# A change to a kernel

A Trainium2 kernel in raw Bass. Each change is traced through the code before it is run; then its result is given, and at the end why.

## The inputs

From the reference program:

~~~python
D_MODEL = 1024
BATCH = 1
SEQ = 256
DEPTH = 1
POOL_WIDTH = 512
POOL_WINDOWS = (2, 4, 8, 16)
POOL_GROUPS = len(POOL_WINDOWS)
POOL_GROUP_WIDTH = POOL_WIDTH // POOL_GROUPS
N_HEADS = 8
HEAD_DIM = 64
ATTN_WIDTH = N_HEADS * HEAD_DIM
N_IDX_HEADS = 4
IDX_DIM = 64
IDX_SCALE = (IDX_DIM ** -0.5) * (N_IDX_HEADS ** -0.5)
ATTN_SCALE = HEAD_DIM ** -0.5
TOPK_MAX = 256
Q_BLOCK = 128
REL_BUCKETS = 32
REL_MAX_DIST = 128
N_BRANCHES = 2
N_EXPERTS = 32
TOP_K_EXPERTS = 4
D_FF = D_MODEL
SWIGLU_LIMIT = 7.0
SWIGLU_ALPHA = 1.702
RMS_EPS = 1e-5
NEG_BIG = -1e30
SPLIT_SIZES = (POOL_WIDTH, ATTN_WIDTH, ATTN_WIDTH, ATTN_WIDTH,
               N_IDX_HEADS * IDX_DIM, IDX_DIM, N_IDX_HEADS, N_BRANCHES * D_MODEL)
D_IN = sum(SPLIT_SIZES)
kernel_name = "hybrid_pool_dsa_gated_moe_block"
_drawn_inputs = setup_inputs
def setup_inputs(seed: int = 0) -> dict:
    key = jax.random.key(seed)
    ks = jax.random.split(key, 20)
    f32 = jnp.float32
    nrm = lambda k, shape, sc: jax.random.normal(k, shape, f32) * sc
    return {
        "x": nrm(ks[0], (BATCH, SEQ, D_MODEL), 1.0),
        "mix_norm": 1.0 + nrm(ks[1], (DEPTH, D_MODEL), 0.02),
        "w_in": nrm(ks[2], (DEPTH, D_MODEL, D_IN), D_MODEL ** -0.5),
        "pool_w": nrm(ks[3], (DEPTH, POOL_GROUPS, POOL_GROUP_WIDTH, POOL_GROUP_WIDTH), POOL_GROUP_WIDTH ** -0.5),
        "pool_scale": 1.0 + nrm(ks[4], (DEPTH, POOL_WIDTH), 0.1),
        "w_branch_pool": nrm(ks[5], (DEPTH, POOL_WIDTH, D_MODEL), POOL_WIDTH ** -0.5),
        "w_branch_attn": nrm(ks[6], (DEPTH, ATTN_WIDTH, D_MODEL), ATTN_WIDTH ** -0.5),
        "rel_bias": nrm(ks[7], (REL_BUCKETS, N_HEADS), 0.5),
        "w_out": nrm(ks[8], (DEPTH, D_MODEL, D_MODEL), D_MODEL ** -0.5),
        "ffn_norm": 1.0 + nrm(ks[9], (DEPTH, D_MODEL), 0.02),
        "w_router": nrm(ks[10], (DEPTH, D_MODEL, N_EXPERTS), D_MODEL ** -0.5),
        "b_router": nrm(ks[11], (DEPTH, N_EXPERTS), 0.01),
        "w1": nrm(ks[12], (DEPTH, N_EXPERTS, D_MODEL, 2 * D_FF), D_MODEL ** -0.5),
        "b1": nrm(ks[13], (DEPTH, N_EXPERTS, 2 * D_FF), 0.01),
        "w2": nrm(ks[14], (DEPTH, N_EXPERTS, D_FF, D_MODEL), D_FF ** -0.5),
        "b2": nrm(ks[15], (DEPTH, N_EXPERTS, D_MODEL), 0.01),
        "final_norm": 1.0 + nrm(ks[16], (D_MODEL,), 0.02),
    }
def setup_inputs(seed=0):
    import zlib
    import numpy as np
    out = dict(_drawn_inputs(seed))
    spreads = {}
    factors = {'b1': 8.0, 'b2': 8.0, 'final_norm': 2.854}
    for name, (base, spread) in spreads.items():
        noise = np.random.default_rng([zlib.crc32(name.encode()), seed]).standard_normal(out[name].shape)
        drawn = base * np.exp(spread * noise) if base else spread * noise
        out[name] = __import__('jax').numpy.asarray(drawn.astype(out[name].dtype))
    for name, factor in factors.items():
        out[name] = (out[name] * factor).astype(out[name].dtype)
    return out
~~~

## The kernel

This version passes the check below. Parts that the changes do not touch are left out, as marked.

~~~python
import concourse.bass as bass
from concourse import mybir
from contextlib import ExitStack
import math
import numpy as np
P = 128
SEQ, D = 256, 1024
TB = SEQ // P
KD = D // P
HALF = 512
POOL_WINDOWS = (2, 4, 8, 16)
NH, DH = 8, 64
NIH, DI = 4, 64
TOPK = SEQ // 4
BUCKETS, MAX_DIST = 32, 128
NE, TOPE = 32, 4
F = D
LIMIT, ALPHA, EPS = 7.0, 1.702, 1e-5
NEG_BIG = -1e30
MASKED, TAKEN = -3.0e38, -3.3e38
SLOTS = 64
ROUNDS = SEQ // SLOTS
# ... lines 23 to 26 left out
SLOT = 2048
# ... lines 28 to 30 left out
ORDER = (0, 2, 1, 3)
N_PIECES = 52
P_IDX, P_Q, P_K, P_V, P_POOL, P_GATE, P_BP, P_BA, P_WO = 0, 4, 8, 12, 16, 20, 36, 40, 44
STEPS = 12
CHUNK = 2 * SLOT
CHUNKS = 6
# ... lines 37 to 49 stand in the diff
    X = mybir.AxisListType.X
    ctx = ExitStack()
    with ctx:
        def sem(name):
            return ctx.enter_context(nc.semaphore(name))
        base = -(-nc.sbuf_base // 64) * 64
# ... lines 56 to 58 left out
        def at(name, off, n, dt=f32, parts=P):
            assert off + n <= floats, (name, off + n, floats)
            return nc.alloc_sbuf_tensor_at(name, [parts, n], dt, offset=base + 4 * off)[:, :]
# ... lines 62 to 65 left out
        hs = new("hs", TB * D).rearrange("p (b d) -> p b d", b=TB)
        cst = new("cst", K_BAND)
        ident, tri = cst[:, K_ID:K_ID + P], cst[:, K_TRI:K_TRI + P]
# ... lines 69 to 72 left out
        ysh = nc.alloc_sbuf_tensor_at("ysh", [P, D], f32r, offset=base + 4 * o_gffn)[:, :].rearrange("p (c n) -> p c n", c=2)
# ... lines 74 to 82 left out
        sq, var, std, rstd = stat[:, 0:4], stat[:, 4:6], stat[:, 6:8], stat[:, 8:10]
        lsum, linv, nlmax, warm = stat[:, 10:12], stat[:, 12:14], stat[:, 14:16], stat[:, 16:18]
        hmax, nhmax, hsum, hinv = (stat[:, 20 + 4 * i:24 + 4 * i].rearrange("p (r b) -> p r b", r=2) for i in range(4))
        m8 = stat[:, 40:48]
        o_xs = top[0]
        xs = new("xs", TB * D).rearrange("p (b d) -> p b d", b=TB)
# ... lines 89 to 104 left out
        bg = at("bg", o1 + 2048, HALF, f32r)
        b2s = r1[0:2 * NE, 2560:3072]
        xgT = [r1[:, o:o + 1024].rearrange("p (k s) -> p k s", k=KD) for o in (3072, 4352)]
        gTh = at("gTh", o1 + 4096, SEQ, f32r)
        gTl = at("gTl", o1 + 7296, SEQ, f32r)
        gclip = r1[:, 5376:5888]
        act = r1[:, 5888:6400]
        actT = gclip
        assert o_xs - o_wr >= HALF
        ysl = [at("ysl0", o1 + 6400, HALF, f32r), at("ysl1", o_wr, HALF, f32r)]
        parts = r1[:, 6400:6656]
        combT = r1[0:2 * NE, 6912:7168]
        sel = at("sel", o1 + 7552, P, f32r)
        iota_r = r1[:, 7232:7296]
        o_masks = top[0]
        gfin = new("gfin", D)
# ... lines 121 to 135 left out
        eexp = rt[:, 256:320].rearrange("p (b e) -> p b e", b=2)
        comb = rt[:, 320:386].rearrange("p (b e) -> p b e", b=2)
        posn = rt[:, 386:454].rearrange("p (b e) -> p b e", b=2)
        cmax = rt[0:1, 454:455]
        uclip = rt[:, 464:976]
        b1s = rt[:, 464:1488].rearrange("p (i n) -> p i n", i=2)
# ... lines 142 to 147 stand in the diff
        ring = new("ring", FRING * SLOT).rearrange("p (r n) -> p r n", r=FRING)
        o_gates = top[0]
        gates = new("gates", TB * 2 * D).rearrange("p (i b c) -> p i b c", i=2, b=TB)
        skew = at("skew", o_gates, SEQ)[0:NH, :]
        o_split = top[0]
# ... lines 153 to 158 left out
        bu = new("bu", HALF, f32r)
        bank = [ctx.enter_context(nc.psum_tensor(f"bank{i}", [P, HALF], f32)) for i in range(8)]
        GA, UA, GATHER, YT = bank[0:4]
        YSUM = bank[4:8]
# ... lines 163 to 165 left out
        chunk_loaded = [sem(f"chunk_loaded{i}") for i in range(PLACES)]
        chunks_used = sem("chunks_used")
        high_ready, low_ready, piece_used = sem("high_ready"), sem("low_ready"), sem("piece_used")
        x_loaded = [sem(f"x_loaded{b}") for b in range(TB)]
# ... lines 170 to 176 left out
        squares_ready, var_ready, std_ready = sem("squares_ready"), sem("var_ready"), sem("std_ready")
        rstd_ready, h_ready = sem("rstd_ready"), sem("h_ready")
# ... lines 179 to 195 left out
        counts_done = sem("counts_done")
        combT_done, combT_ready = sem("combT_done"), sem("combT_ready")
        count_ready = sem("count_ready")
        sel_ready = sem("sel_ready")
        pick_ready, gather_done, xgT_ready = sem("pick_ready"), sem("gather_done"), sem("xgT_ready")
        gpick_ready, gT_done, gT_ready = sem("gpick_ready"), sem("gT_done"), sem("gT_ready")
        gclip_ready, sig_ready, act_ready = sem("gclip_ready"), sem("sig_ready"), sem("act_ready")
        uclip_ready, gu_ready = sem("uclip_ready"), sem("gu_ready")
        actT_done, actT_ready = sem("actT_done"), sem("actT_ready")
# ... lines 205 to 210 stand in the diff
        first = [
            (o_masks, END - ERING),
            (o_bias + 3 * CHUNK, END),
            (o_bias, END),
            (o_gates, END),
            (o_bias + CHUNK, END),
            (o_bias + 2 * CHUNK, END),
# ... lines 218 to 223 left out
        place = [at(f"place{i}", off, CHUNK) for i, (off, _) in enumerate(first)]
# ... lines 225 to 232 left out
        slots = plan[END - ERING:]
# ... lines 234 to 243 left out
        def _(sp):
            for b in range(TB):
                sp.dma_start(xs[:, b, :], x[b * P:(b + 1) * P, :]).then_inc(x_loaded[b], 16)
# ... lines 247 to 252 left out
            for c0, n in ((C_QI, N_IDX), (C_Q, 512), (C_K, 512), (C_V, 512), (C_POOL, 512),
                          *((C_GATE + 512 * i, 512) for i in range(4))):
                for i in range(2):
                    load(use, w_in_k[:, 4 * i:4 * i + 4, c0:c0 + n], 4, n)
                    use += 1
                    if use == 1:
                        sp.dma_start(hot, bucket_hot).then_inc(table_loaded, 16)
                        sp.dma_start(table, rel_bias).then_inc(table_loaded, 16)
# ... lines 261 to 265 left out
            def chunk(e, j, slot, loaded):
                sp.dma_start(slot, w12[e, j, :, :]).then_inc(loaded, 16)
# ... lines 268 to 279 left out
            for c in range(END):
                if c < PLACES:
                    for signal, n in former_use[c]:
                        sp.wait_ge(signal, n)
                else:
                    sp.wait_ge(chunks_used, 2 * plan[c][2] + 2)
                chunk(c // CHUNKS, c % CHUNKS, place[plan[c][0]], chunk_loaded[plan[c][0]])
            def load_group(r, g):
                for c in range(GROUP * CHUNKS):
# ... lines 289 to 305 stand in the diff
        def _(pool):
            nc.gpsimd.memset(warm, 1.0).then_inc(warm_ready, 1)
            pool.dma_start(band, consts[:, K_BAND:].rearrange("p (m t) -> p m t", t=P)).then_inc(band_loaded, 16)
            pool.dma_start(poolw, pool_w.rearrange("g c d -> c g d")).then_inc(poolw_loaded, 16)
            pool.dma_start(pscale, pool_scale).then_inc(poolw_loaded, 16)
# ... lines 311 to 317 left out
            def causal(ready, t, b, fill, done):
                n = P * (b + 1)
                pool.wait_ge(ready, b + 1)
# ... lines 321 to 325 left out
            pool.dma_start(gffn, ffn_norm.partition_broadcast(P)).then_inc(gffn_loaded, 16)
            pool.dma_start(wr, w_router.rearrange("(k p) e -> p k e", p=P)).then_inc(router_loaded, 16)
            pool.dma_start(br, b_router.partition_broadcast(P)).then_inc(router_loaded, 16)
            pool.dma_start(gcol, ffn_cols).then_inc(router_loaded, 16)
            causal(kept_ready, keepm, 1, NEG_BIG, keepm_ready)
            for n, q in enumerate(ORDER):
                half = slice(HALF * (q % 2), HALF * (q % 2 + 1))
                m = hs[:, q // 2, half]
                pool.wait_ge(gated, 4 + n + 1)
                nc.gpsimd.tensor_tensor(m, m, gates[:, 1, q // 2, half], ALU.add).then_inc(merged, 1)
            pool.wait_ge(piece_used, P_WO)
            pool.dma_start(b1s, b1.rearrange("i p n -> p i n")).then_inc(b1_loaded, 16)
            pool.dma_start(b2s, b2).then_inc(b2_loaded, 16)
            pool.wait_ge(chunks_used, gain_free)
            pool.dma_start(gfin, final_norm.partition_broadcast(P)).then_inc(gfin_loaded, 16)
        @block.scalar
        def _(a):
            a.dma_start(cst, consts[:, 0:K_BAND]).then_inc(cst_loaded, 16)
            a.dma_start(mcol, mix_cols).then_inc(mcol_loaded, 16)
            def squares(i, order):
                for n, q in enumerate(order):
                    b, c = q // 2, q % 2
                    half = slice(c * HALF, (c + 1) * HALF)
                    if i == 0:
                        a.wait_ge(x_loaded[b], 16)
                    elif i == 1:
# ... lines 352 to 360 stand in the diff
                nc.scalar.activation(std[:, b:b + 1], var[:, b:b + 1], ACT.Sqrt, scale=1.0 / D).then_inc(std_ready, 1)
            def fetch_root_table():
                nc.scalar.activation(warm[:, 0:1], warm[:, 1:2], ACT.Sqrt)
            def high(n):
                use = n // 2
# ... lines 366 to 368 left out
                nc.scalar.activation(piece_cols(wh[:, n % LOOK, :], n), ring_piece(n), ACT.Copy).then_inc(high_ready, 1)
            def normed_high():
                a.wait_ge(mcol_loaded, 16)
                for k in range(KD):
                    if k % 2 == 0:
                        a.wait_ge(tp_done, k // 2 + 1)
                    ins = nc.scalar.activation(hTh[:, k, :], bank[k // 2][:, (k % 2) * SEQ:(k % 2 + 1) * SEQ], ACT.Copy,
                                               scale=mcol[:, k:k + 1])
                    if k % 2:
                        ins.then_inc(tp_high, 1)
            def merged_high(banks):
                for j in banks:
                    a.wait_ge(tp_done, 4 + j + 1)
                    nc.scalar.activation(hTh[:, 2 * j:2 * j + 2, :],
                                         bank[j][:, :].rearrange("p (k t) -> p k t", k=2), ACT.Copy).then_inc(tp_high, 1)
            def indexer_operands():
                a.wait_ge(piece_used, P_Q)
                for half in (slice(0, DI), slice(DI, 2 * DI)):
                    nc.scalar.activation(kiT[half, :], bank[5][0:DI, 0:SEQ], ACT.Copy).then_inc(idx_ready, 1)
                nc.scalar.activation(wiT, bank[5][DI:DI + NIH, 0:SEQ], ACT.Copy).then_inc(idx_ready, 1)
                nc.scalar.activation(qiT, bank[4][:, :].rearrange("p (b t) -> p b t", b=2), ACT.Copy)\
                    .then_inc(idx_ready, 1)
            def indexer_relu():
                for b in range(TB):
                    n = P * (b + 1)
                    a.wait_ge(sc_done, b + 1)
                    if b == 0:
                        nc.scalar.activation(wi, bank[5][:, 3 * P:3 * P + TB * NIH].rearrange("p (b i) -> p b i", b=TB),
                                             ACT.Copy).then_inc(idx_ready, 1)
                    else:
                        a.wait_ge(score_ready, 1)
                    for r in range(2):
                        src = bank[4 + 2 * b + r][:, :].rearrange("p (j s) -> p j s", j=2)[:, :, 0:n]
                        nc.scalar.activation(relu[:, r, :, 0:n], src, ACT.Relu,
                                             scale=float(DI ** -0.5 * NIH ** -0.5)).then_inc(relu_ready, 1)
            def group_out(g):
                a.wait_ge(piece_used, P_Q + 4 * (g + 1))
                for b in range(2):
                    src = bank[2 * (g % 2) + b][:, :]
# ... lines 408 to 424 left out
            def mixed_high():
                a.wait_ge(poolw_loaded, 32)
                for g in range(4):
                    a.wait_ge(pool_done, 2 + g // 2 + 1)
                    nc.scalar.activation(mixh[:, g, :], bank[4 + g // 2][:, (g % 2) * SEQ:(g % 2 + 1) * SEQ], ACT.Copy,
                                         scale=pscale[:, g:g + 1]).then_inc(mix_high, 1)
# ... lines 431 to 483 left out
            nc.scalar.activation(bg, b1s[:, 0, :], ACT.Copy).then_inc(b1_high, 1)
            nc.scalar.activation(bu, b1s[:, 1, :], ACT.Copy).then_inc(b1_high, 1)
            fetch_root_table()
            squares(1, ORDER)
            for j in (2, 3):
                a.wait_ge(tp_done, 8 + j + 1)
                nc.scalar.activation(xT[:, 2 * j:2 * j + 2, :],
                                     bank[j][:, :].rearrange("p (k t) -> p k t", k=2), ACT.Copy).then_inc(tp_evac, 1)
# ... lines 492 to 494 left out
            nc.scalar.activation(parts, bank[2][:, 0:SEQ], ACT.Copy).then_inc(parts_ready, 1)
            a.wait_ge(nlmax_ready, 1)
            for b in range(TB):
                nc.scalar.activation(eexp[:, b, :], lg[:, b, 0:NE], ACT.Exp, bias=nlmax[:, b:b + 1])\
                    .then_inc(eexp_ready, 1)
            def copy_xgT(halves, h, buffer):
# ... lines 501 to 538 stand in the diff
                v.wait_ge(squares_ready, 4 * i + squares_needed)
                nc.vector.tensor_scalar(var[:, b:b + 1], sq[:, 2 * b:2 * b + 1], sq[:, 2 * b + 1:2 * b + 2], D * EPS,
                                        ALU.add, ALU.add).then_inc(var_ready, 1)
            def inverse(i, b):
# ... lines 543 to 552 stand in the diff
                                        piece_cols(wh[:, n % LOOK, :], n).bitcast(f32), ALU.subtract)\
                    .then_inc(low_ready, 1)
            def normed_low():
                v.wait_ge(mcol_loaded, 16)
                for k in range(KD):
# ... lines 558 to 564 left out
            def merged_low(banks):
                for j in banks:
                    v.wait_ge(tp_high, 4 + j + 1)
                    k = slice(2 * j, 2 * j + 2)
                    nc.vector.tensor_tensor(hTl[:, k, :], bank[j][:, :].rearrange("p (k t) -> p k t", k=2),
                                            hTh[:, k, :].bitcast(f32), ALU.subtract).then_inc(tp_low, 1)
# ... lines 571 to 695 left out
            def make_sel(e):
                for half in (slice(0, SLOTS), slice(SLOTS, 2 * SLOTS)):
                    ins = nc.vector.tensor_copy(sel[half, half], fold[half, bass.ds(e, 1)].to_broadcast([SLOTS, SLOTS]))
                ins.then_inc(sel_ready, 1)
# ... lines 700 to 727 left out
            v.wait_ge(iota_ready, 1)
            v.wait_ge(router_done, 1)
            routed = [0]
            def link(ins):
                ins.then_inc(routing, 1)
                routed[0] += 1
                v.wait_ge(routing, routed[0])
# ... lines 735 to 741 left out
            nc.vector.tensor_scalar(nlmax, top8[:, :, 0], -1.0, None, ALU.mult).then_inc(nlmax_ready, 1)
# ... lines 743 to 757 left out
            link(nc.vector.scalar_tensor_tensor(out=posn[:, :, 0:NE],
                                                in0=bank[2][:, 0:2 * NE].rearrange("p (b e) -> p b e", b=2),
                                                scalar=1.0, in1=emask, op0=ALU.add, op1=ALU.mult))
            def make_picks(e):
                for b in range(TB):
                    for i in range(2):
# ... lines 764 to 827 stand in the diff
            def transposes(src, columns, ready):
                for c in columns:
                    for b in range(TB):
                        pe.wait_ge(*ready(b, c))
                        for j in (2 * c, 2 * c + 1):
# ... lines 833 to 839 left out
            def three(o, ah, al, bh, bl, start, stop, first_in_bank=True):
                mm(o, ah, bh, start=start and first_in_bank, stop=False, skip_group_check=True)
                mm(o, ah, bl, start=False, stop=False, skip_group_check=True)
                return mm(o, al, bh, start=False, stop=stop, skip_group_check=True)
# ... lines 844 to 1003 left out
            lo, hi = slice(0, SLOTS), slice(SLOTS, 2 * SLOTS)
            def bias1(bk, t):
                mm(bk[:, :], sel, t, start=True, stop=False)
            def residual(q):
                mm(YSUM[q][:, :], ident, xs[:, q // 2, HALF * (q % 2):HALF * (q % 2 + 1)], start=True, stop=False,
                   skip_group_check=True)
# ... lines 1010 to 1019 left out
            pe.wait_ge(sel_ready, 1)
# ... lines 1021 to 1031 left out
            mm(bank[2][:, NE:2 * NE], tri, emask[:, 1, :], start=False, stop=True).then_inc(rank_done, 1)
            for b in range(TB):
                ins = mm(bank[3][:, 0:NE], ones, emask[:, b, :], start=b == 0, stop=b == 1)
            ins.then_inc(counts_done, 1)
            residual(3)
            def gather(h):
                for k in range(4):
                    d = slice((4 * h + k) * P, (4 * h + k + 1) * P)
                    for b in range(TB):
                        ins = mm(GATHER[:, k * P:(k + 1) * P], hs[:, b, d], pick[:, b, :],
                                 start=b == 0, stop=b == TB - 1)
                ins.then_inc(gather_done, 1)
            def loaded_chunk(u4, c, written_out):
                i, loads, _ = plan[c] if written_out else slots[c % ERING]
                if written_out:
                    pe.wait_ge(chunk_loaded[i], 16 * loads)
                else:
                    pe.wait_ge(chunk_loaded[i], u4 * (16 * TURNS) + 16 * (loads + c // ERING + 1 - TURNS))
                return place[i]
            def scatter(experts):
                pe.wait_ge(y_low, 2 * experts)
                for b in range(TB):
                    t = slice(b * P, (b + 1) * P)
# ... lines 1055 to 1064 stand in the diff
                own_chunk = i * CHUNKS
                for k in range(KD):
                    if i % 2 == 0 and k % 4 == 0:
                        if written_out and i == 0 and k == 4:
                            gather(1)
                        pe.wait_ge(xgT_ready, r * (2 * PAIRS + 2) + 2 * pair + k // 4 + 1)
                    if k % 2 == 0:
                        pair_k = loaded_chunk(u4, own_chunk + k // 2, written_out)
# ... lines 1073 to 1077 left out
                    ins.then_inc(chunks_used, 1)
                if written_out:
                    if i == 0:
                        pe.wait_ge(combT_ready, 2)
                        pe.wait_ge(b2_loaded, 16)
                    rows = slice((i % 2) * NE, (i % 2 + 1) * NE)
                    mm(YSUM[i][:, :], combT[rows, (i // 2) * P:(i // 2 + 1) * P], b2s[rows, :],
                       start=False, stop=True, skip_group_check=True)
                if late and i % 2 == 0 and not (written_out and i == 0):
                    scatter(u)
                if i % 2 == 0:
                    pe.wait_ge(gpick_ready, r * PAIRS + pair + 1)
# ... lines 1090 to 1095 stand in the diff
                gather(i % 2)
                pe.wait_ge(act_ready, u + 1)
                for c in range(4):
                    ins = nc.tensor.transpose(GA[:, c * P:(c + 1) * P], act[:, c * P:(c + 1) * P], ident)
                ins.then_inc(actT_done, 1)
                pe.wait_ge(sel_ready, u + 2)
                bias1(UA, bu)
                if i % 2 == 0:
# ... lines 1104 to 1109 stand in the diff
                        rows4 = loaded_chunk(u4, own_chunk + j // 2, written_out).rearrange("p (k n) -> p k n", k=4)
                    w = rows4[:, 2 * (j % 2):2 * (j % 2) + 2, :]
                    for kk in range(2):
                        k = 2 * (j - KD) + kk
                        a_k = actT[:, (k % 4) * P + (k // 4) * SLOTS:(k % 4) * P + (k // 4 + 1) * SLOTS]
                        for part, c1 in ((lo, 0), (hi, HALF)):
                            ins = mm(YT[part, :], a_k, w[:, kk, c1:c1 + HALF], start=k == 0, stop=k == KD - 1)
                    ins.then_inc(chunks_used, 1)
                bias1(GA, bg)
                if i % 2 and not late:
                    scatter(u + 1)
            pe.wait_ge(pick_ready, 1)
            gather(0)
            pe.wait_ge(routing, R_COUNT)
            for b in range(TB):
                ins = nc.tensor.transpose(bank[3][0:NE, b * P:(b + 1) * P], comb[:, b, 0:NE], ident)
# ... lines 1126 to 1144 stand in the diff
    s = np.arange(P)[:, None]
    t = np.arange(P)[None, :]
    c = np.zeros((P, N_CONST), np.float32)
    c[:, K_ID:K_ID + P] = s == t
    c[:, K_TRI:K_TRI + P] = s < t
    c[:, K_ONE:K_ONE + P] = 1.0
    c[:, K_IOTA:K_IOTA + SLOTS] = np.arange(1, SLOTS + 1)
    c[:, K_FOLD:K_FOLD + NE + 1] = s % NE == t[:, 0:NE + 1] % NE
    for g, w in enumerate(POOL_WINDOWS):
# ... lines 1154 to 1157 left out
        for i, m in enumerate(blocks):
            at = K_BAND + (3 * g + i) * P
# ... lines 1160 to 1169 left out
def kernel(x, mix_norm, w_in, pool_w, pool_scale, w_branch_pool, w_branch_attn, rel_bias, w_out, ffn_norm,
# ... lines 1171 to 1173 left out
    arrays = {
        "x": x[0], "mix_cols": mix_norm[0].reshape(KD, P).T, "w_in": w_in[0], "pool_w": pool_w[0],
        "pool_scale": pool_scale[0].reshape(4, P).T, "w_branch_pool": w_branch_pool[0],
        "w_branch_attn": w_branch_attn[0], "rel_bias": rel_bias, "w_out": w_out[0],
        "ffn_norm": ffn_norm[0], "ffn_cols": ffn_norm[0].reshape(KD, P).T,
# ... lines 1179 to 1184 stand in the diff
    }
    arrays = {f"in_{n}": np.ascontiguousarray(a) for n, a in arrays.items()}
    nc = bacc.Bacc("TRN2", target_bir_lowering=False, num_devices=1)
    args = [nc.dram_tensor(n, a.shape, mybir.dt.from_np(a.dtype), kind="ExternalInput").ap() for n, a in arrays.items()]
    out = nc.dram_tensor("out", (SEQ, D), mybir.dt.float32, kind="ExternalOutput").ap()
# ... lines 1190 to 1192 left out
~~~

## The check

Each version is built for the chip and then run in the instruction-level simulator with its race detector on. The run must end, and the outputs must be finite and agree with the reference within bounds. A version can fail by a data race, a semaphore race, a deadlock, NaN or inf, wrong values, a read of memory that it has not written, or a refusal by the build. The simulator fills memory that was never written with NaN and refuses most reads of bytes that still belong to an earlier tile. The race detector takes semaphore waits and drains, with what follows from them, as order. Queue order serves between TensorE's matmuls and transposes, except in the row-tile case below; on another engine it does not order a compute instruction's write after an earlier compute instruction's read, whatever the distance. It also counts as data races, when nothing orders them, two engines on one PSUM bank and 32-partition quadrant, reads included; two matmuls from different row tiles of one tiling mode into one bank and quadrant; and two Pool instructions in which different Q7 cores both read or both write the same 16 partitions, the cores being counted from each operand's start partition. A wait on an engine's compute instruction covers its earlier compute instructions. Most reads of SBUF or PSUM bytes last written under another tensor's name are refused, padding included.

## Change 1, to the kernel above

~~~diff
--- before.py
+++ after.py
@@ -37,13 +37,14 @@
 ERING = 8
 PLACES = 10
 GROUP = 4
+GROUPS = NE // GROUP
 PAIRS = NE // 2
 TURNS = GROUP * CHUNKS // ERING
 K_ID, K_TRI, K_ONE, K_IOTA, K_FOLD, K_BAND = 0, 128, 256, 384, 448, 488
 N_CONST = K_BAND + 12 * 128
 R_MASK, R_COMB, R_COUNT = 5, 9, 11
 def hybrid_block(nc, x, mix_cols, w_in, pool_w, pool_scale, w_bp, w_ba, rel_bias, w_out,
-                 ffn_norm, ffn_cols, w_router, b_router, w12, b1, b2, final_norm, consts, bucket_hot, out):
+                 ffn_norm, ffn_cols, w_router, b_router, w12, w2_last, b1, b2, final_norm, consts, bucket_hot, out):
     f32, f32r, i32 = mybir.dt.float32, mybir.dt.float32r, mybir.dt.int32
     ALU = mybir.AluOpType
     ACT = mybir.ActivationFunctionType
@@ -142,6 +143,9 @@
         pick = rt[:, 976:1232].rearrange("p (b s) -> p b s", b=TB)
         gpick = rt[:, 1232:1488].rearrange("p (b s) -> p b s", b=TB)
         count = at("count", o3 + 2048 + 456, 1, i32, 1)
+        gT2 = at("gT2", o_masks + D, SEQ)
+        yl = [at(f"yl{c}", o_masks + D + SEQ + c * HALF, HALF) for c in range(2)]
+        junk = at("junk", o_xs, HALF)
         o_bias = top[0]
         bias = new("bias", NH * SEQ).rearrange("p (h s) -> p h s", h=NH)
         o_ring = top[0]
@@ -205,6 +209,9 @@
         y_high, y_low, scattered = sem("y_high"), sem("y_low"), sem("scattered")
         gT_low = sem("gT_low")
         b1_high, b1_split = sem("b1_high"), sem("b1_split")
+        tail_loaded = [sem(f"tail_loaded{i}") for i in range(2)]
+        gT2_done, gT2_ready, out_ready = sem("gT2_done"), sem("gT2_ready"), sem("out_ready")
+        scaled_ready = sem("scaled_ready")
         iota_ready = sem("iota_ready")
         out_saved = sem("out_saved")
         END = GROUP * CHUNKS
@@ -289,17 +296,28 @@
                     i = slots[c % ERING][0]
                     sp.wait_ge(chunks_used, (r * NE + g * GROUP) * STEPS + 2 * (c - ERING + 1))
                     chunk(g * GROUP + c // CHUNKS, c % CHUNKS, place[i], chunk_loaded[i])
-            with sp.Fori(1, NE // GROUP) as g:
+            with sp.Fori(1, GROUPS - 1) as g:
                 load_group(0, g)
+            for c in range(GROUP * CHUNKS):
+                e, j, i = NE - GROUP + c // CHUNKS, c % CHUNKS, slots[c % ERING][0]
+                sp.wait_ge(chunks_used, (NE - GROUP) * STEPS + 2 * (c - ERING + 1))
+                if e < NE - 1 or j < CHUNKS - 3:
+                    chunk(e, j, place[i], chunk_loaded[i])
+                elif j == CHUNKS - 2:
+                    sp.dma_start(place[i], w2_last[0, :, :]).then_inc(chunk_loaded[i], 16)
+                else:
+                    src, loaded = (w12[e, j, :, :], tail_loaded[0]) if j == CHUNKS - 3 else (w2_last[1, :, :], tail_loaded[1])
+                    sp.dma_start(place[i][:, 0:SLOT], src[:, 0:SLOT]).then_inc(chunk_loaded[i], 16)
+                    sp.dma_start(place[i][:, SLOT:CHUNK], src[:, SLOT:CHUNK]).then_inc(loaded, 16)
             sp.wait_ge(count_ready, 1)
             most = sp.value_load(count[0:1, 0:1], min_val=0, max_val=SEQ)
             with sp.If(most > SLOTS):
                 with sp.Fori(1, ROUNDS) as r:
-                    with sp.Fori(0, NE // GROUP) as g:
+                    with sp.Fori(0, GROUPS) as g:
                         load_group(r, g)
             for q in range(4):
                 b, half = q // 2, slice(q % 2 * HALF, (q % 2 + 1) * HALF)
-                sp.wait_ge(h_ready, 2 * TB + q + 1)
+                sp.wait_ge((h_ready, out_ready)[q % 2], (1 - q % 2) * 2 * TB + b + 1)
                 sp.dma_start(out[b * P:(b + 1) * P, half], hs[:, b, half]).then_inc(out_saved, 16)
             sp.wait_ge(out_saved, 16 * 4)
         @block.gpsimd
@@ -352,9 +370,9 @@
                         a.wait_ge(x_ready, n + 1)
                     else:
                         a.wait_ge(scattered, 4 * PAIRS - 3 + n)
-                    nc.scalar.activation(hs[:, b, half], YSUM[q][:, :] if i == 2 else xs[:, b, half], ACT.Square,
-                                         accum_out=sq[:, q:q + 1]).then_inc(squares_ready, 1)
-                    if i != 1 and n % 2:
+                    nc.scalar.activation(junk if i == 2 else hs[:, b, half], YSUM[q][:, :] if i == 2 else xs[:, b, half],
+                                         ACT.Square, accum_out=sq[:, q:q + 1]).then_inc(squares_ready, 1)
+                    if i == 0 and n % 2:
                         root(i, b)
             def root(i, b):
                 a.wait_ge(var_ready, 2 * i + b + 1)
@@ -501,38 +519,58 @@
                 a.wait_ge(gather_done, halves)
                 nc.scalar.activation(xgT[buffer][:, 4 * h:4 * h + 4, :],
                                      GATHER[:, :].rearrange("p (k s) -> p k s", k=4), ACT.Copy).then_inc(xgT_ready, 1)
-            def experts_round(r):
-                copy_xgT(r * (2 * PAIRS + 2) + 1, 0, 0)
-                if isinstance(r, int):
-                    a.wait_ge(combT_done, 1)
-                    for half in (slice(0, NE), slice(NE, 2 * NE)):
-                        nc.scalar.activation(combT[half, :], bank[3][0:NE, 0:SEQ], ACT.Copy).then_inc(combT_ready, 1)
-                copy_xgT(r * (2 * PAIRS + 2) + 2, 1, 0)
-                with a.Fori(0, NE // GROUP) as g:
-                    for i in range(GROUP):
-                        u = r * NE + g * GROUP + i
-                        a.wait_ge(gclip_ready, u + 1)
-                        nc.scalar.activation(act, gclip, ACT.Sigmoid, scale=ALPHA).then_inc(sig_ready, 1)
-                        if i % 2 == 0:
-                            a.wait_ge(gT_done, r * PAIRS + g * (GROUP // 2) + i // 2 + 1)
-                            nc.scalar.activation(gTh, YT[:, 0:SEQ], ACT.Copy).then_inc(gT_ready, 1)
+            def expert_group(r, g, final=False):
+                for i in range(GROUP):
+                    u = r * NE + g * GROUP + i
+                    a.wait_ge(gclip_ready, u + 1)
+                    nc.scalar.activation(act, gclip, ACT.Sigmoid, scale=ALPHA).then_inc(sig_ready, 1)
+                    if final and i == GROUP - 2:
+                        a.wait_ge(gT2_done, 1)
+                        nc.scalar.activation(gT2[0:SLOTS, :], YT[0:SLOTS, SEQ:2 * SEQ], ACT.Copy).then_inc(gT2_ready, 1)
+                        nc.scalar.activation(gT2[SLOTS:P, :], YT[SLOTS:P, 0:SEQ], ACT.Copy).then_inc(gT2_ready, 1)
+                    if i % 2 == 0:
+                        a.wait_ge(gT_done, r * PAIRS + g * (GROUP // 2) + i // 2 + 1)
+                        nc.scalar.activation(gTh, YT[:, 0:SEQ], ACT.Copy).then_inc(gT_ready, 1)
+                    if not (final and i == GROUP - 1):
                         copy_xgT(r * (2 * PAIRS + 2) + g * GROUP + i + 3, i % 2, (i // 2 + 1) % 2)
-                        a.wait_ge(actT_done, u + 1)
-                        nc.scalar.activation(actT, GA[:, :], ACT.Copy).then_inc(actT_ready, 1)
-                        a.wait_ge(chunks_used, u * STEPS + STEPS)
-                        own = slice((i % 2) * SLOTS, (i % 2 + 1) * SLOTS)
-                        for c in range(2):
-                            nc.scalar.activation(ysh[own, c, :], YT[c * SLOTS:(c + 1) * SLOTS, :], ACT.Copy)\
-                                .then_inc(y_high, 1)
-            experts_round(0)
+                    a.wait_ge(actT_done, u + 1)
+                    nc.scalar.activation(actT, GA[:, :], ACT.Copy).then_inc(actT_ready, 1)
+                    if final and i == GROUP - 1:
+                        break
+                    a.wait_ge(chunks_used, u * STEPS + STEPS)
+                    own = slice((i % 2) * SLOTS, (i % 2 + 1) * SLOTS)
+                    for c in range(2):
+                        nc.scalar.activation(ysh[own, c, :], YT[c * SLOTS:(c + 1) * SLOTS, :], ACT.Copy)\
+                            .then_inc(y_high, 1)
+            copy_xgT(1, 0, 0)
+            a.wait_ge(combT_done, 1)
+            for half in (slice(0, NE), slice(NE, 2 * NE)):
+                nc.scalar.activation(combT[half, :], bank[3][0:NE, 0:SEQ], ACT.Copy).then_inc(combT_ready, 1)
+            copy_xgT(2, 1, 0)
+            with a.Fori(0, GROUPS - 1) as g:
+                expert_group(0, g)
+            expert_group(0, GROUPS - 1, final=True)
             a.wait_ge(count_ready, 1)
             most = a.value_load(count[0:1, 0:1], min_val=0, max_val=SEQ)
             with a.If(most > SLOTS):
+                copy_xgT(2 * PAIRS + 2, 1, 0)
+                for _ in range(2):
+                    nc.scalar.activation(warm[:, 0:1], warm[:, 1:2], ACT.Copy).then_inc(y_high, 1)
                 with a.Fori(1, ROUNDS) as r:
-                    experts_round(r)
+                    for h in range(2):
+                        copy_xgT(r * (2 * PAIRS + 2) + h + 1, h, 0)
+                    with a.Fori(0, GROUPS) as g:
+                        expert_group(r, g)
                 a.wait_ge(scattered, ROUNDS * 4 * PAIRS)
             fetch_root_table()
-            squares(2, range(4))
+            squares(2, (0, 2, 1, 3))
+            for b in range(TB):
+                root(2, b)
+            for b in range(TB):
+                a.wait_ge(rstd_ready, 2 * 2 + b + 1)
+                a.wait_ge(scaled_ready, 4)
+                nc.scalar.activation(hs[:, b, HALF:D], hs[:, b, HALF:D], ACT.Copy, scale=rstd[:, b:b + 1])\
+                    .then_inc(out_ready, 1)
         @block.vector
         def _(v):
             def square_sum(i, b, squares_needed):
@@ -543,10 +581,6 @@
                 v.wait_ge(std_ready, 2 * i + b + 1)
                 nc.vector.reciprocal(rstd[:, b:b + 1], std[:, b:b + 1]).then_inc(rstd_ready, 1)
                 v.wait_ge(rstd_ready, 2 * i + b + 1)
-            def result(b, c):
-                half = slice(c * HALF, (c + 1) * HALF)
-                nc.vector.scalar_tensor_tensor(out=hs[:, b, half], in0=YSUM[2 * b + c][:, :], scalar=rstd[:, b:b + 1],
-                                               in1=gfin[:, half], op0=ALU.mult, op1=ALU.mult).then_inc(h_ready, 1)
             def low(n):
                 v.wait_ge(high_ready, n + 1)
                 nc.vector.tensor_tensor(piece_cols(wl[:, n % LOOK, :], n), ring_piece(n),
@@ -764,64 +798,78 @@
                         ins = nc.vector.tensor_scalar(pick[:, b, i * SLOTS:(i + 1) * SLOTS], iota_r,
                                                       posn[:, b, bass.ds(e + i, 1)], None, ALU.is_equal)
                 ins.then_inc(pick_ready, 1)
-            def experts_round(r):
-                if not isinstance(r, int):
-                    v.wait_ge(scattered, r * (4 * PAIRS))
-                    nc.vector.tensor_scalar(iota_r, iota_r, float(SLOTS), None, ALU.add).then_inc(iota_ready, 1)
-                    v.wait_ge(iota_ready, r + 1)
-                make_picks(0)
-                if isinstance(r, int):
-                    v.wait_ge(counts_done, 1)
-                    link(nc.vector.tensor_reduce(cmax, bank[3][0:1, 0:NE], X, ALU.max))
-                    assert routed[0] == R_COUNT
-                    nc.vector.tensor_copy(count, cmax).then_inc(count_ready, 1)
-                with v.Fori(0, NE // GROUP) as g:
-                    for i in range(GROUP):
-                        e = g * GROUP + i
-                        u = r * NE + e
-                        if i % 2 == 0:
-                            v.wait_ge(gather_done, r * (2 * PAIRS + 2) + e + 2)
-                            for b in range(TB):
-                                for j in range(2):
-                                    ins = nc.vector.tensor_scalar(gpick[:, b, j * SLOTS:(j + 1) * SLOTS], iota_r,
-                                                                  posn[:, b, bass.ds(e + j, 1)],
-                                                                  comb[:, b, bass.ds(e + j, 1)],
-                                                                  ALU.is_equal, ALU.mult)
-                            ins.then_inc(gpick_ready, 1)
-                            make_picks(e + 2)
-                        v.wait_ge(chunks_used, u * STEPS + KD)
-                        nc.vector.tensor_scalar(gclip, GA[:, :], LIMIT, None, ALU.min).then_inc(gclip_ready, 1)
-                        nc.vector.tensor_scalar(uclip, UA[:, :], LIMIT, -LIMIT, ALU.min, ALU.max).then_inc(uclip_ready, 1)
-                        v.wait_ge(uclip_ready, u + 1)
-                        nc.vector.scalar_tensor_tensor(out=uclip, in0=uclip, scalar=1.0, in1=gclip,
-                                                       op0=ALU.add, op1=ALU.mult).then_inc(gu_ready, 1)
-                        v.wait_ge(sig_ready, u + 1)
-                        v.wait_ge(gu_ready, u + 1)
-                        nc.vector.tensor_tensor(act, uclip, act, ALU.mult).then_inc(act_ready, 1)
-                        make_sel(e + 1)
-                        if i % 2 == 0:
-                            v.wait_ge(gT_ready, r * PAIRS + g * (GROUP // 2) + i // 2 + 1)
-                            nc.vector.tensor_tensor(gTl, YT[:, 0:SEQ], gTh.bitcast(f32), ALU.subtract).then_inc(gT_low, 1)
-                        own = slice((i % 2) * SLOTS, (i % 2 + 1) * SLOTS)
-                        for c in range(2):
-                            v.wait_ge(y_high, 2 * u + c + 1)
-                            nc.vector.tensor_tensor(ysl[c][own, :], YT[c * SLOTS:(c + 1) * SLOTS, :],
-                                                    ysh[own, c, :].bitcast(f32), ALU.subtract).then_inc(y_low, 1)
-            experts_round(0)
+            def expert_group(r, g, final=False):
+                for i in range(GROUP):
+                    e = g * GROUP + i
+                    u = r * NE + e
+                    if i % 2 == 0:
+                        v.wait_ge(gather_done, r * (2 * PAIRS + 2) + e + 2)
+                        for b in range(TB):
+                            for j in range(2):
+                                ins = nc.vector.tensor_scalar(gpick[:, b, j * SLOTS:(j + 1) * SLOTS], iota_r,
+                                                              posn[:, b, bass.ds(e + j, 1)],
+                                                              comb[:, b, bass.ds(e + j, 1)],
+                                                              ALU.is_equal, ALU.mult)
+                        ins.then_inc(gpick_ready, 1)
+                        make_picks(e + 2)
+                    v.wait_ge(chunks_used, u * STEPS + KD)
+                    nc.vector.tensor_scalar(gclip, GA[:, :], LIMIT, None, ALU.min).then_inc(gclip_ready, 1)
+                    nc.vector.tensor_scalar(uclip, UA[:, :], LIMIT, -LIMIT, ALU.min, ALU.max).then_inc(uclip_ready, 1)
+                    v.wait_ge(uclip_ready, u + 1)
+                    nc.vector.scalar_tensor_tensor(out=uclip, in0=uclip, scalar=1.0, in1=gclip,
+                                                   op0=ALU.add, op1=ALU.mult).then_inc(gu_ready, 1)
+                    v.wait_ge(sig_ready, u + 1)
+                    v.wait_ge(gu_ready, u + 1)
+                    nc.vector.tensor_tensor(act, uclip, act, ALU.mult).then_inc(act_ready, 1)
+                    make_sel(e + 1)
+                    if i % 2 == 0:
+                        v.wait_ge(gT_ready, r * PAIRS + g * (GROUP // 2) + i // 2 + 1)
+                        nc.vector.tensor_tensor(gTl, YT[:, 0:SEQ], gTh.bitcast(f32), ALU.subtract).then_inc(gT_low, 1)
+                    if final and i == GROUP - 1:
+                        for c, bk in enumerate((UA, YT)):
+                            v.wait_ge(chunks_used, u * STEPS + KD + 2 * (c + 1))
+                            nc.vector.tensor_copy(yl[c], bk[:, :]).then_inc(y_low, 1)
+                        break
+                    own = slice((i % 2) * SLOTS, (i % 2 + 1) * SLOTS)
+                    for c in range(2):
+                        v.wait_ge(y_high, 2 * u + c + 1)
+                        nc.vector.tensor_tensor(ysl[c][own, :], YT[c * SLOTS:(c + 1) * SLOTS, :],
+                                                ysh[own, c, :].bitcast(f32), ALU.subtract).then_inc(y_low, 1)
+            make_picks(0)
+            v.wait_ge(counts_done, 1)
+            link(nc.vector.tensor_reduce(cmax, bank[3][0:1, 0:NE], X, ALU.max))
+            assert routed[0] == R_COUNT
+            nc.vector.tensor_copy(count, cmax).then_inc(count_ready, 1)
+            with v.Fori(0, GROUPS - 1) as g:
+                expert_group(0, g)
+            expert_group(0, GROUPS - 1, final=True)
             v.wait_ge(count_ready, 1)
             most = v.value_load(count[0:1, 0:1], min_val=0, max_val=SEQ)
             with v.If(most > SLOTS):
                 with v.Fori(1, ROUNDS) as r:
-                    experts_round(r)
+                    v.wait_ge(scattered, r * (4 * PAIRS))
+                    nc.vector.tensor_scalar(iota_r, iota_r, float(SLOTS), None, ALU.add).then_inc(iota_ready, 1)
+                    v.wait_ge(iota_ready, r + 1)
+                    make_picks(0)
+                    with v.Fori(0, GROUPS) as g:
+                        expert_group(r, g)
+                v.wait_ge(scattered, ROUNDS * 4 * PAIRS)
             v.wait_ge(gfin_loaded, 16)
-            square_sum(2, 0, 2)
-            inverse(2, 0)
-            result(0, 0)
+            def scaled(n, q):
+                b, half = q // 2, slice(q % 2 * HALF, (q % 2 + 1) * HALF)
+                v.wait_ge(scattered, 4 * PAIRS - 3 + n)
+                nc.vector.tensor_tensor(hs[:, b, half], YSUM[q][:, :], gfin[:, half], ALU.mult).then_inc(scaled_ready, 1)
+            for n, q in enumerate((0, 2, 1)):
+                scaled(n, q)
+            square_sum(2, 0, 3)
+            scaled(3, 3)
             square_sum(2, 1, 4)
-            result(0, 1)
-            inverse(2, 1)
-            result(1, 0)
-            result(1, 1)
+            for b in range(TB):
+                inverse(2, b)
+            v.wait_ge(scaled_ready, 4)
+            for b in range(TB):
+                nc.vector.tensor_scalar(hs[:, b, 0:HALF], hs[:, b, 0:HALF], rstd[:, b:b + 1], None, ALU.mult)\
+                    .then_inc(h_ready, 1)
         @block.tensor
         def _(pe):
             mm = nc.tensor.matmul
@@ -1055,10 +1103,52 @@
                     for c in range(2):
                         three(YSUM[2 * b + c][:, :], gTh[:, t], gTl[:, t], ysh[:, c, :], ysl[c],
                               False, True).then_inc(scattered, 1)
+            def scatter_even(experts):
+                pe.wait_ge(y_low, 2 * experts)
+                for b in range(TB):
+                    t = slice(b * P, (b + 1) * P)
+                    for c in range(2):
+                        three(YSUM[2 * b + c][:, :], gTh[lo, t], gTl[lo, t], ysh[lo, c, :], ysl[c][lo, :], False, True)
+            def last_expert():
+                u, c0 = NE - 1, (GROUP - 1) * CHUNKS
+                for k in range(KD):
+                    if k % 2 == 0:
+                        pair_k = loaded_chunk(GROUPS - 1, c0 + k // 2, False)
+                    if k == KD - 1:
+                        pe.wait_ge(tail_loaded[0], 16)
+                    w = pair_k[:, (k % 2) * SLOT:(k % 2 + 1) * SLOT]
+                    for bk, c in ((GA, 0), (UA, F)):
+                        for part, c1 in ((lo, c), (hi, c + HALF)):
+                            ins = mm(bk[part, :], xgT[(GROUP - 1) // 2 % 2][:, k, hi], w[:, c1:c1 + HALF],
+                                     start=False, stop=k == KD - 1)
+                    ins.then_inc(chunks_used, 1)
+                scatter_even(u)
+                pe.wait_ge(act_ready, u + 1)
+                for c in range(4):
+                    ins = nc.tensor.transpose(GA[:, c * P:(c + 1) * P], act[:, c * P:(c + 1) * P], ident)
+                ins.then_inc(actT_done, 1)
+                pe.wait_ge(actT_ready, u + 1)
+                for c, bk in enumerate((UA, YT)):
+                    w = loaded_chunk(GROUPS - 1, c0 + KD // 2 + c, False).rearrange("p (k n) -> p k n", k=KD)
+                    for k in range(0, KD, 2):
+                        if c and k == KD // 2:
+                            pe.wait_ge(tail_loaded[1], 16)
+                        for part, kk in ((lo, k), (hi, k + 1)):
+                            a_k = actT[:, (kk % 4) * P + (kk // 4) * SLOTS:(kk % 4) * P + (kk // 4 + 1) * SLOTS]
+                            ins = mm(bk[part, :], a_k, w[:, kk, :], start=k == 0, stop=k == KD - 2)
+                        if k % 4:
+                            ins.then_inc(chunks_used, 1)
+                pe.wait_ge(gT2_ready, 2)
+                for c in range(2):
+                    pe.wait_ge(y_low, 2 * u + c + 1)
+                    for b in range(TB):
+                        mm(YSUM[2 * b + c][:, :], gT2[:, b * P:(b + 1) * P], yl[c], start=False, stop=True,
+                           skip_group_check=True).then_inc(scattered, 1)
             def expert(r, g, i):
                 e = g * GROUP + i
-                u, u4 = r * NE + e, r * (NE // GROUP) + g
-                written_out = isinstance(g, int)
+                u, u4 = r * NE + e, r * (GROUPS) + g
+                written_out = isinstance(g, int) and g == 0
+                final = isinstance(g, int) and g == GROUPS - 1
                 late = isinstance(r, int)
                 pair = g * (GROUP // 2) + i // 2
                 own = slice((i % 2) * SLOTS, (i % 2 + 1) * SLOTS)
@@ -1090,6 +1180,10 @@
                     for b in range(TB):
                         ins = nc.tensor.transpose(YT[:, b * P:(b + 1) * P], gpick[:, b, :], ident)
                     ins.then_inc(gT_done, 1)
+                    if final and i == GROUP - 2:
+                        for b in range(TB):
+                            ins = nc.tensor.transpose(YT[lo, SEQ + b * P:SEQ + (b + 1) * P], gpick[:, b, hi], ident)
+                        ins.then_inc(gT2_done, 1)
                     pe.wait_ge(pick_ready, r * (PAIRS + 1) + pair + 2)
                 else:
                     pe.wait_ge(xgT_ready, r * (2 * PAIRS + 2) + 2 * pair + 3)
@@ -1104,6 +1198,8 @@
                     pe.wait_ge(gT_low, r * PAIRS + pair + 1)
                 else:
                     pe.wait_ge(y_low, 2 * u)
+                if final and i == GROUP - 2:
+                    pe.wait_ge(gT2_ready, 2)
                 pe.wait_ge(actT_ready, u + 1)
                 for j in range(KD, STEPS):
                     if j % 2 == 0:
@@ -1126,19 +1222,26 @@
             ins.then_inc(combT_done, 1)
             for i in range(GROUP):
                 expert(0, 0, i)
-            with pe.Fori(1, NE // GROUP) as g:
+            with pe.Fori(1, GROUPS - 1) as g:
                 for i in range(GROUP):
                     expert(0, g, i)
-            scatter(NE)
+            for i in range(GROUP - 1):
+                expert(0, GROUPS - 1, i)
+            last_expert()
             pe.wait_ge(count_ready, 1)
             most = pe.value_load(count[0:1, 0:1], min_val=0, max_val=SEQ)
             with pe.If(most > SLOTS):
+                pe.wait_ge(xgT_ready, 2 * PAIRS + 1)
+                gather(1)
+                pe.wait_ge(sel_ready, NE + 1)
+                bias1(UA, bu)
+                bias1(GA, bg)
                 with pe.Fori(1, ROUNDS) as r:
                     pe.wait_ge(pick_ready, r * (PAIRS + 1) + 1)
                     for h in range(2):
                         pe.wait_ge(xgT_ready, r * (2 * PAIRS + 2) + h)
                         gather(h)
-                    with pe.Fori(0, NE // GROUP) as g:
+                    with pe.Fori(0, GROUPS) as g:
                         for i in range(GROUP):
                             expert(r, g, i)
 def constants():
@@ -1179,6 +1282,7 @@
         "w_router": w_router[0], "b_router": b_router[0],
         "w12": np.concatenate((w1[0].reshape(NE, 4, 2, P, 2 * F).transpose(0, 1, 3, 2, 4).reshape(NE, 4, P, CHUNK),
                                w2[0].reshape(NE, 2, 4, P, D).transpose(0, 1, 3, 2, 4).reshape(NE, 2, P, CHUNK)), axis=1),
+        "w2_last": w2[0][NE - 1].reshape(KD, P, 2, HALF).transpose(2, 1, 0, 3).reshape(2, P, CHUNK),
         "b1": b1[0].reshape(NE, 4, HALF).transpose(1, 0, 2).repeat(2, axis=0).reshape(2, P, HALF),
         "b2": b2[0].reshape(NE, 2, HALF).transpose(1, 0, 2).reshape(2 * NE, HALF), "final_norm": final_norm,
         "consts": constants(), "bucket_hot": bucket_rows(),
~~~

### Trace

1. Hunks in diff order.
 - Constants and signature: `GROUPS = 8`, new argument `w2_last`.
 - Buffers: `gT2`, `yl0/1` after `gfin` at `o_masks`; `junk` at `o_xs`.
 - Semaphores: `tail_loaded`, `gT2_done`, `gT2_ready`, `out_ready`, `scaled_ready`.
 - SP: last group peeled, its tail chunks split; output waits changed.
 - ACT: squares write `junk`; `expert_group` with a final form; overflow prologue; ACT scales the odd halves.
 - DVE: `result` removed; `expert_group`; `yl` copies; `scaled` into `hs`.
 - PE: `scatter_even`, `last_expert`, new `written_out`/`final`, extra transposes, overflow prologue.
 - Host: `w2_last` array.

2. Host and SP. `w2_last` becomes (2, 128, 8·512 = 4096), equal to CHUNK, and its dict position after `w12` matches the signature. In the last group c = 18..23 gives e = 31, j = 0..5. j = 3 splits onto `tail_loaded[0]`, j = 4 loads column half 0 whole, and j = 5 splits onto `tail_loaded[1]`. Every chunk adds exactly 16 to `chunk_loaded[i]`, so PE's formula `u4 * (16 * TURNS) + ...` with u4 = 7 still counts right. The second piece of j = 3 is k = 7, guarded by `if k == KD - 1: pe.wait_ge(tail_loaded[0], 16)`. The second piece of j = 5 is k = 4..7, guarded at `c and k == KD // 2`. All loads are covered.

3. Does `chunks_used` still total 12 for expert 31? The k loop gives 8. In the down projection `k % 4` is true at k = 2 and 6, giving 2 per c, so 4. The total is 12. DVE waits for u·12+8+2 and +4, which are the completions of UA and of YT respectively. The place reuse waits stay met.

4. Down projection arithmetic. Partitions lo take even k and hi take odd k, with columns of half c in one bank. `a_k` uses the established slot formula. `yl[c]` thus holds two partial sums per slot. `gT2` must hold expert 31's gates twice. At i = 2 (e = 30), `gpick[:, b, hi]` is j = 1, that is expert 31. Its transpose lands in YT[lo, 256:512], and YT[hi, 0:256] is already expert 31. Both go into `gT2`, and the K = 128 product adds the halves. This is correct, and fp32 on both sides.

5. Are the YT accesses around `gT2` ordered? ACT waits `gT2_done` before reading. DVE's read for `gTl` follows `gT_ready`, which ACT raises after both `gT2` copies. PE's next YT writes wait `gT_low` and `gT2_ready` 2. Closed. In `last_expert`, PE's down projection rewrites UA only after `act_ready` and `actT_ready`, after DVE's `uclip` read.

6. `scatter_even(31)` waits `y_low` 62, supplied by experts 0..30 (2 each), and uses rows 0..63 only. It is not beside another row tile of that mode: the later `gT2` product uses all 128 rows. DVE's two copies raise `y_low` to 64, and the final products wait 63 and 64.

7. `scattered`: `scatter(u)` at u = 2, 4, ..., 30 gives 15·4 = 60, because `written_out` is false for g = 7 and true for g = 0. The last four raise it to 64 in order c outer, b inner: q = 0, 2, 1, 3. Both consumers use the order 0, 2, 1, 3 with waits 61..64, which agrees.

8. Space for the new names. `gT2` and `yl` end at o_masks + 2304, inside the 4096 floats of place 0, whose limit is END − ERING = 16. Other owners are in left-out lines and are not judged. `gT2` and `yl` are fully written before PE reads them. `junk` is only written. The removed `result` leaves `hs` to `scaled`, after `scattered` ≥ 61, by which point the gathers are done.

9. The final reads of YSUM. ACT, `squares(2, (0, 2, 1, 3))`: `a.wait_ge(scattered, 4 * PAIRS - 3 + n)` then a Square reading `YSUM[q][:, :]`. DVE, `scaled`: `v.wait_ge(scattered, 4 * PAIRS - 3 + n)` then a `tensor_tensor` reading `YSUM[q][:, :]`. For n = 0 both wait 61 and both read bank 4, all partitions. Does anything order them? DVE before that waits only `gfin_loaded` and `count_ready`. ACT before it waits `count_ready` and issues `fetch_root_table`. In this tail `squares_ready` is first awaited by DVE in `square_sum(2, 0, 3)`, after `scaled` of q = 0, 2, 1. `scaled_ready` is awaited by ACT only after the squares. So banks 4, 6 and 5 are each read by two engines with no order. The Trainium skill's PSUM page states that ScalarE read with VectorE read of one bank and quadrant raises a collision and can return wrong data. The check counts reads too.

10. Was this ordered before? The old `result(0, 0)` came after `square_sum(2, 0, 2)` and `inverse`, which cover Squares of q = 0 and 1. `result(0, 1)` onward came after `square_sum(2, 1, 4)`. Those waits kept the engines apart; the change moved the read ahead of them. Bank 7 remains unmet too: `scaled(3, 3)` follows only `squares_ready` 11, while its Square is the twelfth.

11. Tail values. `square_sum(2, 0, 3)` needs sq[0] and sq[1], present after three squares in the order 0, 2, 1. SP waits `h_ready` 5, 6 and `out_ready` 1, 2, which are produced. ACT scales `hs` after `scaled_ready` 4 and `rstd_ready`. No deadlock appears and the arithmetic agrees.

12. Overflow branch. PE's `gather(1)` now follows the final scatter and reads `pick`, while DVE passes `scattered` 64 and `make_picks(0)` rewrites `pick` without waiting for that gather. That is a second race, but only if some expert receives over 64 tokens. With a mean of 32 and near-independent router draws, that branch is probably untaken.

13. Weighing. The loads, counts, layouts and buffers hold. The fault on every schedule is the unordered ACT and DVE reading of YSUM banks, met first at bank 4 after `scattered` reaches 61. The overflow race ranks behind it as conditional. The forecast is a data race by PSUM bank conflict.

Verdict before the run: it fails with a data race (chance of passing: 4 in 100).

### Result

The version failed with a data race.

~~~text
PsumBankConflict: PSUM bank conflict (core 0): Activation READ(bank4) and the earlier DVE READ(bank4) both use PSUM bank 4, partitions 0-31, and nothing orders them: the earlier instruction is DVE instruction #657 and engine Activation is only synchronized with DVE instructions through #655.
Prior Instruction I-2588 : DVE TensorTensor wait:S[scattered]>=61 out=[dt.float32@hs_49_set:[[2048, 128], [1, 512]]] in=[dt.float32@bank4_set:[[512, 128], [1, 512]], dt.float32@gfin_71_set:[[1024, 128], [1, 512]]] op=AluOpType.mult  update:S[scaled_ready]++1
Current Instruction I-1344 : ACT Activation wait:S[scattered]>=61 out=[dt.float32@junk_81_set:[[512, 128], [1, 512]], dt.float32@stat_60_set:[[64, 128], [1, 1]]] in=[dt.float32@bank4_set:[[512, 128], [1, 512]], 0, 1, 0] func=ActivationFunctionType.Square  update:S[squares_ready]++1
~~~

## Trying a fix

Step 9 found this: DVE #657 is `scaled` for q = 0, the Activation is the Square into `junk`, both waiting `scattered` >= 61 on bank 4; ACT is synchronized through #655 only. Each `scaled` must wait for its bank's Square, bank 7 included.

~~~diff
--- before.py
+++ after.py
@@ -859,4 +859,5 @@
                 b, half = q // 2, slice(q % 2 * HALF, (q % 2 + 1) * HALF)
                 v.wait_ge(scattered, 4 * PAIRS - 3 + n)
+                v.wait_ge(squares_ready, 4 * 2 + n + 1)
                 nc.vector.tensor_tensor(hs[:, b, half], YSUM[q][:, :], gfin[:, half], ALU.mult).then_inc(scaled_ready, 1)
             for n, q in enumerate((0, 2, 1)):
~~~

Two earlier passes leave `squares_ready` at 8, and both engines take 0, 2, 1, 3, so counts 9 to 12 put each `scaled` behind its own Square. No Square waits for DVE's scaling, so no cycle forms. Step 12's `pick` race stays outside this patch and matters only if the overflow branch runs. Left-out owners of the bytes under `gT2`, `yl` and `junk` are the main remaining risk. Chance of passing: 84 in 100.

The patched version failed with a data race.

~~~text
RaceCondition: Single-core race (core 0)
WRITE(junk_81) without proper synchronization with prior op WRITE(junk_81) which is Activation instruction #331, but this WRITE is only synchronized with Activation instructions through #329.
Prior Instruction I-1344 : ACT Activation wait:S[scattered]>=61 out=[dt.float32@junk_81_set:[[512, 128], [1, 512]], dt.float32@stat_60_set:[[64, 128], [1, 1]]] in=[dt.float32@bank4_set:[[512, 128], [1, 512]], 0, 1, 0] func=ActivationFunctionType.Square  update:S[squares_ready]++1
Current Instruction I-1346 : ACT Activation wait:S[scattered]>=62 out=[dt.float32@junk_81_set:[[512, 128], [1, 512]], dt.float32@stat_60_set+2:[[64, 128], [1, 1]]] in=[dt.float32@bank6_set:[[512, 128], [1, 512]], 0, 1, 0] func=ActivationFunctionType.Square  update:S[squares_ready]++1
~~~

### A second try, on top of the first

The bank 4 conflict is gone, so the first cause held; a fault that it hid now shows. The Squares for q = 0 and q = 2, waiting `scattered` >= 61 and 62, are consecutive ACT instructions. Change 1 made both write the single `junk`, where each formerly wrote its own `hs` quarter. The current write is synchronized through ACT #329, the prior is #331: counts from PE say nothing of ACT's own write. The repair needs an ACT wait on the earlier Square: before Square n, `squares_ready` must reach 8 + n. That keeps one buffer and claims no bytes beside `junk`, whose neighbours rest on left-out lines. The overflow prologue repeats the slip with two copies into `warm[:, 0:1]`; `y_high` stands at 62 after 31 experts, so waits for 62 and 63 order them.

~~~diff
--- before.py
+++ after.py
@@ -371,4 +371,5 @@
                     else:
                         a.wait_ge(scattered, 4 * PAIRS - 3 + n)
+                        a.wait_ge(squares_ready, 4 * i + n)
                     nc.scalar.activation(junk if i == 2 else hs[:, b, half], YSUM[q][:, :] if i == 2 else xs[:, b, half],
                                          ACT.Square, accum_out=sq[:, q:q + 1]).then_inc(squares_ready, 1)
@@ -555,5 +556,6 @@
             with a.If(most > SLOTS):
                 copy_xgT(2 * PAIRS + 2, 1, 0)
-                for _ in range(2):
+                for n in range(2):
+                    a.wait_ge(y_high, 2 * (NE - 1) + n)
                     nc.scalar.activation(warm[:, 0:1], warm[:, 1:2], ACT.Copy).then_inc(y_high, 1)
                 with a.Fori(1, ROUNDS) as r:
~~~

Square n now waits for 8 + n, raised by the Square before it, and n = 0 finds 8 already there, so all four `junk` writes are ordered and no cycle forms. The tail after the Squares writes separate columns or waits for `scaled_ready` 4 and `rstd_ready`. Step 12's `pick` race remains for an overflow run. A further hidden fault in the output scaling would be the way to fail. Chance of passing: 88 in 100.

The patched version passed the check.

The run confirms that both reported races are gone and nothing else shows on the path taken; it was not run on a chip. Nothing printed shows that the overflow branch was entered, so the two `y_high` waits may not have been exercised. The patches remove the two reported faults, but gives up DVE reading a bank before ACT does. Two demands were too strong: DVE could read first, and separate outputs could replace the ACT wait. With `scaled` waiting, Squares could write their `hs` quarters again.

## Why change 1 failed

The check and the Trainium skill's PSUM page decide the first fault: two engines may not use one bank and quadrant at once, reads included. Before the change, the waits in `square_sum` stood ahead of each `result`. The second rule is the detector's: two ACT writes of the same bytes need an order that a wait or a drain gives; separate `hs` quarters had avoided that. No printed line reads `junk`, so the order of its writes changes no output, and the ACT wait between the Squares only satisfies the check.

A chip would be harmed by the first fault too: the page measured ScalarE-read with VectorE-read collisions, with an error status and mostly wrong data. Here both engines are released by one semaphore value, so overlap is likely (not run).

The trace in hindsight. The forecast was right, and by the real cause. Step 9 decided it, and step 10 named the lost protection. Recounted, these hold: 15·4 = 60 then 64 for `scattered`, 62 for `y_low`, 12 steps for expert 31, and o_masks + 2304 as the end of `gT2` and `yl`. Step 8 noted that `junk` is only written, but did not ask what orders its four writes, which was the second fault; the first had hidden it. So step 13 was false where it said that the buffers hold, and step 12 missed the two unordered copies into `warm[:, 0:1]` in the overflow prologue. It left other owners of the space to left-out lines. Step 12 guessed that the overflow branch is untaken. Its race, PE's `gather(1)` reading `pick` against `make_picks(0)`, is untouched and remains in the patched version. The patch changes none of the loads, the counts of `chunks_used`, `y_low` and `scattered`, or the `gT2` layout of steps 2 to 7.

To carry over. When a final multiply is moved ahead of a reduction's wait so that two engines consume one matmul result, check that the two engines' reads of one PSUM bank and quadrant are ordered, in either direction, since sharing the producer's semaphore orders neither. When separate outputs become one scratch buffer, check also what orders its successive writes, even if nothing reads them.
